# A change to a kernel

A Trainium2 kernel in raw Bass for eight cores. Each change is traced through the code before it is run; then its result is given, and at the end why.

## The inputs

From the reference program:

~~~python
D_MODEL = 2048
BATCH = 8
SEQ = 2048
DEPTH = 1
CHUNK = 64
N_META = 16
E_CONV = D_MODEL // 2
E_SSM = D_MODEL // 2
CONV_WIDTH = 31
SSM_GROUP = 16
SSM_STATE = 64
N_SSM_GROUPS = E_SSM // SSM_GROUP
NORM_EPS = 1e-6
LN_EPS = 1e-5
DT_MIN = 1e-3
DT_MAX = 1e-1
IN_SPLITS = (E_CONV, E_CONV, E_CONV, E_SSM, E_SSM, D_MODEL, D_MODEL)
IN_WIDTH = sum(IN_SPLITS)
kernel_name = "gated_conformer_s5_hybrid_block"
def setup_inputs(seed: int = 0) -> dict:
    key = jax.random.key(seed)
    ks = jax.random.split(key, 24)
    f32 = jnp.float32
    nrm = lambda k, shape, scale: jax.random.normal(k, shape, f32) * scale
    n_idx = jnp.arange(SSM_STATE, dtype=f32)
    lam_re = -0.5 + 0.01 * jax.random.normal(ks[10], (N_SSM_GROUPS, SSM_STATE), f32)
    lam_im = math.pi * n_idx[None, :] + 0.01 * jax.random.normal(ks[11], (N_SSM_GROUPS, SSM_STATE), f32)
    log_step = jax.random.uniform(ks[12], (N_SSM_GROUPS,), f32,
                                  math.log(DT_MIN), math.log(DT_MAX))
    return {
        "x": nrm(ks[0], (BATCH, SEQ, D_MODEL), 1.0),
        "meta": nrm(ks[1], (N_META, D_MODEL), 1.0),
        "norm_g": 1.0 + nrm(ks[2], (D_MODEL,), 0.01),
        "w_in": nrm(ks[3], (D_MODEL, IN_WIDTH), D_MODEL ** -0.5),
        "b_gate": nrm(ks[4], (2 * D_MODEL,), 0.01),
        "dw_w": nrm(ks[5], (CONV_WIDTH, 1, E_CONV), CONV_WIDTH ** -0.5),
        "dw_b": nrm(ks[6], (E_CONV,), 0.01),
        "ln_g": 1.0 + nrm(ks[7], (E_CONV,), 0.01),
        "ln_b": nrm(ks[8], (E_CONV,), 0.01),
        "w_conv": nrm(ks[9], (E_CONV, D_MODEL), E_CONV ** -0.5),
        "lam_re": lam_re,
        "lam_im": lam_im,
        "log_step": log_step,
        "b_re": nrm(ks[13], (N_SSM_GROUPS, SSM_STATE, SSM_GROUP), (2 * SSM_GROUP) ** -0.5),
        "b_im": nrm(ks[14], (N_SSM_GROUPS, SSM_STATE, SSM_GROUP), (2 * SSM_GROUP) ** -0.5),
        "c_re": nrm(ks[15], (N_SSM_GROUPS, SSM_GROUP, SSM_STATE), (2 * SSM_STATE) ** -0.5),
        "c_im": nrm(ks[16], (N_SSM_GROUPS, SSM_GROUP, SSM_STATE), (2 * SSM_STATE) ** -0.5),
        "d_skip": nrm(ks[17], (E_SSM,), 1.0),
        "w_glu": nrm(ks[18], (E_SSM, E_SSM), E_SSM ** -0.5),
        "b_glu": nrm(ks[19], (E_SSM,), 0.01),
        "w_ssm": nrm(ks[20], (E_SSM, D_MODEL), E_SSM ** -0.5),
        "w_out": nrm(ks[21], (D_MODEL, D_MODEL), D_MODEL ** -0.5),
        "final_g": 1.0 + nrm(ks[22], (D_MODEL,), 0.01),
    }
~~~

## The kernel

This version passes the check below. Parts that the changes do not touch are left out, as marked.

~~~python
import math
from contextlib import ExitStack
import numpy as np
import concourse.bass as bass
import concourse.mybir as mybir
from concourse.bass_utils import run_bass_kernel_spmd
F32 = mybir.dt.float32
BF16 = mybir.dt.bfloat16
I32 = mybir.dt.int32
AF = mybir.ActivationFunctionType
ALU = mybir.AluOpType
D = 2048
SEQ = 2048
NM = 16
NCORES = 8
E = 1024
NORM_EPS = 1e-6
LN_EPS = 1e-5
MAGIC = 12582912.0
PI = math.pi
TWO_PI = 2.0 * math.pi
C_V, C_G, C_ZC, C_U, C_ZS, C_GLC, C_GLS = 0, 1024, 2048, 3072, 4096, 5120, 7168
NTILE = 16
NCH = 258
BASE = 16512
TOP = 229368
# ... lines 27 to 31 left out
PRW = 312
class Src:
    def __init__(self, sem, step):
        self.sem, self.step, self.count = sem, step, 0
        self.snap = {}
def _mx(dst, more):
    for k, v in more.items():
        if dst.get(k, 0) < v:
            dst[k] = v
class Buf:
    def __init__(self, home=None, lo=0, hi=0):
        self.home, self.lo, self.hi = home, lo, hi
        self.w, self.r, self.p = {}, {}, {}
        self.on = home is None
        self.dead = False
class Sched:
    def __init__(self):
        self.eng = {}
        self.live = []
    def add_engine(self, name, sem):
        self.eng[name] = dict(src=Src(sem, 1), insts=[], known={})
    def touch(self, b):
        if b.on:
            assert not b.dead, b.home
            return
        b.on = True
        for o in self.live:
            if o.home != b.home and o.lo < b.hi and b.lo < o.hi:
                _mx(b.p, o.w)
                _mx(b.p, o.r)
                _mx(b.p, o.p)
                o.dead = True
        self.live.append(b)
    def op(self, eng, fn, r=(), w=(), a=(), signal=True, src=None, after=()):
        En = self.eng[eng]
        s = src if src is not None else En["src"]
        need = {}
        for b in r:
            self.touch(b)
            _mx(need, b.w if b.w else b.p)
        for b in w:
            self.touch(b)
            _mx(need, b.w)
            _mx(need, b.r)
            _mx(need, b.p)
        for b in a:
            self.touch(b)
            if b.r:
                _mx(b.p, b.w)
                _mx(b.p, b.r)
                b.w, b.r = {}, {}
            _mx(need, b.p)
        for ds, v in after:
            if need.get(ds, 0) < v:
                need[ds] = v
        kn = En["known"]
        waits = []
        for ds, v in sorted(need.items(), key=lambda t: -t[1]):
            if eng == "pe" and ds is En["src"]:
                continue
            if kn.get(ds, 0) >= v:
                continue
            waits.append((ds, v))
        out = []
        for ds, v in waits:
            if kn.get(ds, 0) >= v:
                continue
            out.append((ds.sem, v))
            _mx(kn, ds.snap.get(v, {}))
            kn[ds] = v
        if signal:
            s.count += s.step
            n = s.count
            s.snap[n] = dict(kn)
            if s is En["src"]:
                s.snap[n][s] = n
            sig = (s.sem, s.step)
        else:
            n = s.count + s.step
            sig = None
        En["insts"].append((out, fn, sig))
        for b in r:
            if b.r.get(s, 0) < n:
                b.r[s] = n
        for b in w:
            b.w = {s: n}
            b.p = {s: n}
            b.r = {}
        for b in a:
            if b.w.get(s, 0) < n:
                b.w[s] = n
        return (s, n)
    def wait_all(self, eng, events):
        En = self.eng[eng]
        En["insts"].append(([(s.sem, n) for s, n in events], None, None))
    def emit(self, name, e):
        for waits, fn, sig in self.eng[name]["insts"]:
            for sem, v in waits:
                e.wait_ge(sem, v)
            if fn is None:
                continue
            ins = fn(e)
            if sig is not None:
                ins.then_inc(sig[0], sig[1])
def build():
    nc = bass.Bass("TRN2", target_bir_lowering=False)
    S = Sched()
    def din(name, shape):
        return nc.dram_tensor(name, list(shape), F32, kind="ExternalInput").ap()
# ... lines 141 to 156 left out
    out = nc.dram_tensor("out", [SEQ, D], F32, kind="ExternalOutput").ap()
    scr = nc.dram_tensor("gscr", [20, 128, 2048], BF16).ap()
    wo_b = nc.dram_tensor("wob", [4, 128, 16, 512], BF16).ap()
    wm_b = nc.dram_tensor("wmb", [20, 128, 8, 128], BF16).ap()
# ... lines 161 to 163 left out
    out_t = out.rearrange("(c t) d -> t c d", t=16)
    es = ExitStack()
    with es:
        def sem(name):
            return es.enter_context(nc.semaphore(name))
        for n in ("pe", "act", "dve", "pool", "sp"):
            S.add_engine(n, sem("s_" + n))
        nsrc = [0]
        def dsrc():
            nsrc[0] += 1
            return Src(sem(f"d{nsrc[0]}"), 16)
        esz = {F32: 4, I32: 4, BF16: 2}
        nt = [0]
        class T:
            def __init__(self, name, shape, dt, off):
                nb = esz[dt]
                for s_ in shape[1:]:
                    nb *= s_
                assert off % 32 == 0 and off >= BASE and off + nb <= TOP, (name, off, nb)
                nt[0] += 1
                self.name = f"{name}_{nt[0]}"
                h = nc.alloc_sbuf_tensor_at(self.name, list(shape), dt, offset=off)
                self.ap = h[tuple(slice(None) for _ in shape)]
                self.lo, self.hi = off, off + nb
            def buf(self, lo=None, hi=None):
                return Buf(self.name, self.lo if lo is None else self.lo + lo,
                           self.hi if hi is None else self.lo + hi)
        pst = [es.enter_context(nc.psum_tensor(f"ps{i}", [128, 1024], F32)) for i in range(4)]
        ps2 = [t[:, :] for t in pst]
        ps = [ps2[j // 2][:, (j % 2) * 512:(j % 2 + 1) * 512] for j in range(8)]
        PB = [Buf() for _ in range(8)]
        def act(out_, in_, func, bias=0.0, scale=1.0, accum=None, r=(), w=(), a=()):
            if accum is None:
                return S.op("act", lambda e: e.activation(out=out_, in_=in_, func=func, bias=bias, scale=scale),
                            r, w, a)
            return S.op("act", lambda e: e.activation(out=out_, in_=in_, func=func, bias=bias, scale=scale,
                                                      accum_out=accum), r, w, a)
        def tt(out_, in0, in1, op, r=(), w=(), a=(), eng="dve"):
            return S.op(eng, lambda e: e.tensor_tensor(out=out_, in0=in0, in1=in1, op=op), r, w, a)
        def ts(out_, in0, s1, s2, op0, op1=None, r=(), w=(), a=(), eng="dve"):
            if op1 is None:
                return S.op(eng, lambda e: e.tensor_scalar(out=out_, in0=in0, scalar1=s1, scalar2=None, op0=op0),
                            r, w, a)
            return S.op(eng, lambda e: e.tensor_scalar(out=out_, in0=in0, scalar1=s1, scalar2=s2, op0=op0,
                                                       op1=op1), r, w, a)
        def stt(out_, in0, scalar, in1, op0, op1, r=(), w=(), a=()):
            return S.op("dve", lambda e: e.scalar_tensor_tensor(out=out_, in0=in0, scalar=scalar, in1=in1,
                                                                op0=op0, op1=op1), r, w, a)
        def cp(eng, out_, in_, r=(), w=(), a=()):
            if eng == "act":
                return S.op("act", lambda e: e.copy(out=out_, in_=in_), r, w, a)
            return S.op(eng, lambda e: e.tensor_copy(out=out_, in_=in_), r, w, a)
        def recip(out_, in_, r=(), w=(), a=()):
            return S.op("dve", lambda e: e.reciprocal(out=out_, in_=in_), r, w, a)
        def mm(out_, lhsT, rhs, start, stop, r=(), w=(), signal=False):
            return S.op("pe", lambda e: e.matmul(out_, lhsT, rhs, start=start, stop=stop), r, w, signal=signal)
        def tr(out_, in_, idn, r=(), w=(), signal=False):
            return S.op("pe", lambda e: e.transpose(out_, in_, idn), r, w, signal=signal)
        def dma(q, out_, in_, src, r=(), w=(), a=(), after=()):
            return S.op(q, lambda e: e.dma_start(out=out_, in_=in_), r, w, a, src=src, after=after)
        coff = [CONST0]
        def const(name, shape, dt):
            nb = esz[dt]
            for s_ in shape[1:]:
                nb *= s_
            t = T(name, shape, dt, coff[0])
            coff[0] += (nb + 31) // 32 * 32
            assert coff[0] <= XM0
            return t, t.buf()
# ... lines 233 to 250 left out
        SSQ, _ = const("ssq", [128, 18], F32)
        RST, _ = const("rst", [128, 18], F32)
        SQ4, _ = const("sq4", [128, 4], F32)
        HPI, HPIb = const("hpi", [128, 1], F32)
        LWOFF = coff[0]
        LW = T("lw", [128, 4, 8, 64], F32, LWOFF)
# ... lines 257 to 259 left out
        XM = T("xm", [128, 4, 16, 512], BF16, XM0)
        XMB = [XM.buf((j // 4) * 16384, (j // 4 + 1) * 16384) for j in range(NTILE)]
        XMM = T("xmm", [128, 16, 16], BF16, XM0 + 65536)
        XMMb = XMM.buf()
        U = T("u", [128, 64, 2, 8, 16], BF16, US0)
        UB = [U.buf(q * 2048, (q + 1) * 2048) for q in range(16)]
        YS = T("ys", [128, 8, 2048], BF16, US0)
        YSB = [[YS.buf(b * 4096 + n * 1024, b * 4096 + n * 1024 + 1024) for n in range(4)] for b in range(8)]
        PT = [T(f"pt{i}", [128, 16, 64], F32, D0 + 4096 * i) for i in range(4)]
        PTb = [t.buf() for t in PT]
        WU = [T(f"wu{i}", [128, 16, 512], BF16, D0 + 16384 + 16384 * i) for i in range(2)]
        WUB = [[t.buf(4096 * c, 4096 * c + 4096) for c in range(4)] for t in WU]
        XS = [T(f"xs{i}", [128, 2048], BF16, D0 + 49152 + 4096 * i) for i in range(2)]
        XSb = [t.buf() for t in XS]
        GF = T("gf", [128, 2048], F32, D0 + 57344)
        GFb = GF.buf()
        UM = T("um", [16, 1024], BF16, D0 + 65536)
        UMb = UM.buf()
        UT = T("ut", [128, 32, 16], F32, D0 + 65536 + 2048)
        UTb = UT.buf()
        XT = [T(f"xt{i}", [128, 2048], F32, D0 + 69632 + 8192 * i) for i in range(3)]
        XTb = [t.buf() for t in XT]
        XTs = [dsrc() for _ in range(3)]
        SMP = T("smp", [128, 16, 64], F32, D0 + 94208)
        SMPb = SMP.buf()
        WUs = [[dsrc() for _ in range(4)] for _ in range(2)]
        io = SMP.ap.rearrange("p a b -> p (a b)")[:, 0:256]
        S.op("pool", lambda e: e.iota(io[:, 0:240], [[1, 240]], base=0, channel_multiplier=-1,
                                      allow_small_or_imprecise_dtypes=True), w=(SMPb,))
        ts(IDP.ap, io[:, 0:240], 0.0, None, ALU.is_equal, r=(SMPb,), w=(IDPb,))
        seq = list(range(6)) + ["m"] + list(range(6, NTILE))
        NSEQ = len(seq)
        def load_x(i, after=()):
            if i >= NSEQ:
                return None
            t = seq[i]
            sl = i % 3
            if t == "m":
                return dma("sp", XT[sl].ap[0:16, :], meta, XTs[sl], w=(XTb[sl],))
            return dma("sp", XT[sl].ap, x_t[t], XTs[sl], w=(XTb[sl],), after=after)
        def load_wu(i, c, after=()):
            dma("pool", WU[i].ap[:, 4 * c:4 * c + 4, :], wu_d[i][:, 4 * c:4 * c + 4, :], WUs[i][c],
                w=(WUB[i][c],), after=after)
        G1R = T("g1r", [1, 2048], F32, D0)
        G1Rb = G1R.buf()
        ON1 = T("on1", [1, 128], F32, D0 + 8192)
        ON1b = ON1.buf()
        S.op("dve", lambda e: e.memset(ON1.ap, 1.0), w=(ON1b,))
        dma("sp", G1R.ap, norm_g.unsqueeze(0), dsrc(), w=(G1Rb,))
        ev_x = {0: load_x(0)}
        for c in range(4):
            load_wu(0, c)
        ev_x[1] = load_x(1)
        ev_x[2] = load_x(2, (ev_x[0],))
        dma("sp", PRM.ap, prm_d, dsrc(), w=(PRMb,))
        for n in range(4):
            mm(ps[n], ON1.ap, G1R.ap[:, n * 512:(n + 1) * 512], True, True, r=(ON1b, G1Rb), w=(PB[n],), signal=True)
        cp("act", GF.ap[:, 0:1024], ps2[0], r=(PB[0], PB[1]), a=(GFb,))
        cp("dve", GF.ap[:, 1024:2048], ps2[1], r=(PB[2], PB[3]), a=(GFb,))
        STB = [Buf() for _ in range(18)]
        def norm(i):
            t = seq[i]
            n = 16 if t == "m" else 128
            xt, xs = XT[i % 3].ap[0:n, :], XS[i % 2].ap[0:n, :]
            bx, bs = XTb[i % 3], XSb[i % 2]
            q, rr = SSQ.ap[0:n, i:i + 1], RST.ap[0:n, i:i + 1]
            act(xs, xt, AF.Square, accum=q, r=(bx,), w=(bs, STB[i]))
            act(q, q, AF.Sqrt, bias=NORM_EPS, scale=1.0 / D, r=(STB[i],), w=(STB[i],))
            recip(rr, q, r=(STB[i],), w=(STB[i],))
            stt(xs, xt, rr, GF.ap[0:n, :], ALU.mult, ALU.mult, r=(bx, GFb, STB[i]), w=(bs,))
        tb = [0]
        def trans(i):
            t = seq[i]
            xs, bs = XS[i % 2], XSb[i % 2]
            if t == "m":
                bk = tb[0] % 4
                tb[0] += 1
                pT = ps[bk].bitcast(BF16)
                for k in range(16):
                    tr(pT[:, k * 16:k * 16 + 16], xs.ap[0:16, k * 128:(k + 1) * 128], ident[0:16, 0:16],
                       r=(bs, IDPb), w=(PB[bk],), signal=(k == 15))
                cp("dve", XMM.ap, pT[:, 0:256].rearrange("p (k t) -> p k t", k=16), r=(PB[bk],), w=(XMMb,))
                return
            for h in range(2):
                bk = tb[0] % 4
                tb[0] += 1
                pT = ps[bk].bitcast(BF16)
                for k8 in range(8):
                    k = 8 * h + k8
                    tr(pT[:, k8 * 128:(k8 + 1) * 128], xs.ap[:, k * 128:(k + 1) * 128], ident,
                       r=(bs, IDPb), w=(PB[bk],), signal=(k8 == 7))
                cp("dve" if h == 0 else "act",
                   XM.ap[:, t // 4, 8 * h:8 * h + 8, (t % 4) * 128:(t % 4 + 1) * 128],
                   pT.rearrange("p (k t) -> p k t", k=8), r=(PB[bk],), a=(XMB[t],))
        def xmt(j, k):
            return XM.ap[:, j // 4, k, (j % 4) * 128:(j % 4 + 1) * 128]
        ub = [0]
        def uproj(i, nb):
            t = seq[i]
            bk = 4 + ub[0] % 4
            ub[0] += 1
            n = 16 if t == "m" else 128
            for k in range(16):
                mm(ps[bk][0:n, :], XMM.ap[:, k, :] if t == "m" else xmt(t, k), WU[nb].ap[:, k, :], k == 0, k == 15,
                   r=(XMMb if t == "m" else XMB[t], WUB[nb][k // 4]), w=(PB[bk],), signal=(k == 15))
            if t == "m":
                cp("act", UM.ap[:, nb * 512:(nb + 1) * 512], ps[bk][0:16, :], r=(PB[bk],), a=(UMb,))
                return
            act(U.ap[:, nb * 32:(nb + 1) * 32, t // 8, t % 8, :],
                ps[bk].rearrange("p (g h) -> p g h", h=16), AF.Copy,
                r=(PB[bk],), a=tuple(UB[nb * 8:nb * 8 + 8]))
        def umeta():
            for par in range(2):
                for nb in range(2):
                    bk = 4 + ub[0] % 4
                    ub[0] += 1
                    mm(ps[bk], SEL8.ap[:, par, :], UM.ap[:, nb * 512:(nb + 1) * 512], True, True,
                       r=(SEL8b, UMb), w=(PB[bk],), signal=True)
                    tt(UT.ap, ps[bk].rearrange("p (g h) -> p g h", h=16),
                       MK16.ap.unsqueeze(1).broadcast_to([128, 32, 16]), ALU.mult, r=(PB[bk], MK16b), w=(UTb,))
                    S.op("dve", lambda e, nb=nb, par=par: e.tensor_reduce(
                        out=UTR.ap[:, nb * 32:(nb + 1) * 32, par], in_=UT.ap, axis=mybir.AxisListType.X,
                        op=ALU.add), r=(UTb,), a=(UTRb,))
            cp("dve", UGM.ap, UTR.ap, r=(UTRb,), w=(UGMb,))
        UTR = T("utr", [128, 64, 2], F32, D0 + 94208 + 3584)
        UTRb = UTR.buf()
        assert D0 + 94208 + 3584 + 512 <= TOP
        def consts():
            def iota(ap, pat, base, cm, b, dt_ok=True):
                S.op("pool", lambda e: e.iota(ap, pat, base=base, channel_multiplier=cm,
                                              allow_small_or_imprecise_dtypes=True), w=(b,))
            iota(IOT.ap, [[1, NCH]], 0, 0, IOTb)
            iota(JJ.ap[:, 0:8], [[-1, 8]], 7, 0, JJb)
            iota(JJ.ap[:, 8:16], [[1, 8]], 1, 0, JJb)
            S.op("pool", lambda e: e.memset(HPI.ap, PI / 2.0), w=(HPIb,))
            v = io[:, 0:128]
            iota(v, [[1, 128]], 0, -1, SMPb)
# ... lines 397 to 416 left out
        def params():
            P = PRM.ap
            lre, lim, stp = P[:, 0:64], P[:, 64:128], P[:, 128:192]
            sm = [SMP.ap[:, i, :] for i in range(14)]
            R = (SMPb, PRMb)
            W = (SMPb,)
            are, th, t1, omf, den, nr, cr, ci, t2 = sm[4:13]
            def frac(dst, srcap):
                ts(t1, srcap, MAGIC, MAGIC, ALU.add, ALU.subtract, r=R, w=W)
                tt(dst, srcap, t1, ALU.subtract, r=R, w=W)
# ... lines 427 to 456 left out
            RT = (SMPb, PRMb, bt_, bn)
# ... lines 458 to 491 left out
        WR = [T(f"wr{i}", [128, 16, 128], BF16, D0 + 4096 * i) for i in range(4)]
        WRb = [t.buf() for t in WR]
        WRs = [dsrc() for _ in range(4)]
        GST = [T(f"gst{i}", [128, 2048], BF16, D0 + 16384 + 4096 * i) for i in range(2)]
        GSTb = [t.buf() for t in GST]
        GSTs = [dsrc() for _ in range(2)]
        YST = [T(f"yst{i}", [128, 2, 8, 128], BF16, D0 + 24576 + 4096 * i) for i in range(2)]
        YSTb = [[t.buf(0, 2048), t.buf(2048, 4096)] for t in YST]
        DD = [T(f"dd{i}", [128, 4, 2, 2, 128], BF16, D0 + 32768 + 4096 * i) for i in range(2)]
        DDb = [t.buf() for t in DD]
        PQ = [T(f"pq{i}", [128, 2, NCH], F32, D0 + 40960 + 2080 * i) for i in range(2)]
        PQb = [t.buf() for t in PQ]
        ZZ = [T(f"zz{i}", [128, NCH], F32, D0 + 45120 + 1056 * i) for i in range(2)]
        ZZb = [t.buf() for t in ZZ]
        SS = [T(f"ss{i}", [128, NCH], F32, D0 + 47232 + 1056 * i) for i in range(2)]
        SSb = [t.buf() for t in SS]
        UGo = (D0 + 90592, D0 + 49344)
        UG = [T(f"ug{i}", [128, 4, 2, 129], BF16, UGo[i]) for i in range(2)]
# ... lines 510 to 523 left out
        CS = [T(f"cs{i}", [128, 4, 2, NCH], F32, CSo[i]) for i in range(2)]
        CSb = [t.buf() for t in CS]
        BCT = [T(f"bct{i}", [128, 4, 4, 16], F32, D0 + 92704 + 1024 * i) for i in range(4)]
        BCTb = [t.buf() for t in BCT]
        BCTs = [dsrc() for _ in range(4)]
        MT = [T(f"mt{i}", [128, 4, 8, 16], F32, D0 + 67648 + 2048 * i) for i in range(4)]
        MTb = [t.buf() for t in MT]
# ... lines 531 to 535 left out
        NG = len(gate_m)
        SCRb = [Buf() for _ in range(NG)]
        scr_slot = {gm[0]: i for i, gm in enumerate(gate_m)}
        def load_gate_w(i):
            if i < NG:
                dma("pool", WR[i % 4].ap, wm_d[gate_m[i][0]], WRs[i % 4], w=(WRb[i % 4],))
        pj = [0]
        def gate_unit(i, n):
# ... lines 544 to 549 left out
            for k in range(16):
                mm(ps[bk], WR[sl].ap[:, k, :], XM.ap[:, n, k, :], k == 0, k == 15,
                   r=(WRb[sl],) + tuple(XMB[4 * n:4 * n + 4]), w=(PB[bk],), signal=(k == 15))
                if k == 7:
                    yield
# ... lines 555 to 558 left out
        def gate_halves():
            for i in range(NG):
                for n in range(4):
                    yield from gate_unit(i, n)
                    yield
        fill = gate_halves()
        def pump(n):
            for _ in range(n):
                next(fill, None)
        mb = [0]
        def misc():
            bk = 6 + mb[0] % 2
            mb[0] += 1
            return bk
        def load_bc(q):
            if q < 16:
                dma("sp", BCT[q % 4].ap, bc_d[:, 4 * q:4 * q + 4], BCTs[q % 4], w=(BCTb[q % 4],))
        def lwv(i, q):
            return LW.ap[:, i, :, 4 * q:4 * q + 4].rearrange("p t g -> p g t").unsqueeze(3).broadcast_to(
                [128, 4, 8, 16])
        def bcv(i, q):
            return BCT[q % 4].ap[:, :, i, :].unsqueeze(2).broadcast_to([128, 4, 8, 16])
        def prep_wt(q):
            s = q % 2
            tt(MT[0].ap, lwv(0, q), bcv(0, q), ALU.mult, r=(LWb, BCTb[q % 4]), w=(MTb[0],))
            tt(MT[1].ap, lwv(1, q), bcv(1, q), ALU.mult, r=(LWb, BCTb[q % 4]), w=(MTb[1],))
            tt(WT[s].ap, MT[0].ap, MT[1].ap, ALU.subtract, r=(MTb[0], MTb[1]), w=(WTb[s],))
            ts(CM[s].ap, BCT[q % 4].ap[:, :, 2, :], SGN.ap, None, ALU.mult, r=(BCTb[q % 4], SGNb), w=(CMb[s],))
        def prep_g1(q):
            s = q % 2
            tt(MT[2].ap, lwv(2, q), bcv(2, q), ALU.mult, r=(LWb, BCTb[q % 4]), w=(MTb[2],))
            tt(MT[3].ap, lwv(3, q), bcv(3, q), ALU.mult, r=(LWb, BCTb[q % 4]), w=(MTb[3],))
            tt(G1[s].ap, MT[2].ap, MT[3].ap, ALU.subtract, r=(MTb[2], MTb[3]), w=(G1b[s],))
        def prep_wv(q):
            s = q % 2
            bk = misc()
            pT = ps[bk].bitcast(BF16)
            for g in range(4):
                tr(pT[:, g * 128:(g + 1) * 128], WT[s].ap[:, g].rearrange("p t h -> p (t h)"), ident,
                   r=(WTb[s], IDPb), w=(PB[bk],), signal=(g == 3))
            p3 = pT[:, 0:512].rearrange("p (g n) -> p g n", g=4)
            act(WV[s].ap[:, :, 0:128], p3, AF.Copy, r=(PB[bk],), a=(WVb[s],))
            act(WV[s].ap[:, :, 128:192], p3[:, :, 0:64], AF.Copy, scale=-1.0, r=(PB[bk],), a=(WVb[s],))
        def prep_m7(q):
            s = q % 2
            tt(DM7[s].ap, MK7.ap.unsqueeze(1).broadcast_to([128, 4, 16]),
               PRM.ap[:, PR_D16 + 4 * q:PR_D16 + 4 * q + 4].unsqueeze(2).broadcast_to([128, 4, 16]), ALU.mult,
               r=(MK7b, PRMb), w=(DM7b[s],))
            bk = misc()
            for g in range(4):
                mm(ps[bk][:, g * 16:(g + 1) * 16], WT[s].ap[:, g].rearrange("p t h -> p (t h)"), CM[s].ap[:, g, :],
                   True, True, r=(WTb[s], CMb[s]), w=(PB[bk],), signal=(g == 3))
            tt(M7[s].ap, ps[bk][:, 0:64].rearrange("p (g h) -> p g h", g=4), DM7[s].ap, ALU.add,
               r=(PB[bk], DM7b[s]), w=(M7b[s],))
        def prep_t(q):
            s = q % 2
            bk = misc()
            for t in range(8):
                sh = 7 - t
                mm(ps[bk][:, t * 64:(t + 1) * 64], IDP.ap[:, 16 * sh:16 * sh + 128],
                   M7[s].ap.rearrange("p g h -> p (g h)"), True, True, r=(IDPb, M7b[s]), w=(PB[bk],),
                   signal=(t == 7))
            act(TT[s].ap.rearrange("p g t h -> p t g h"), ps[bk].rearrange("p (t g h) -> p t g h", t=8, g=4), AF.Copy,
                r=(PB[bk],), w=(TTb[s],))
        def prep_g2(q):
            s = q % 2
            bk = misc()
            mm(ps[bk], PERM.ap, G1[s].ap.rearrange("p g t h -> p (g t h)"), True, True, r=(PERMb, G1b[s]),
               w=(PB[bk],), signal=True)
            act(G2[s].ap.rearrange("p g t h -> p (g t h)"), ps[bk], AF.Copy, r=(PB[bk],), w=(G2b[s],))
        def tab_a(q):
            s = q % 2
            for g in range(4):
                act(CS[s].ap[:, g, 0, :], IOT.ap, AF.Copy, scale=OM8.ap[:, 4 * q + g:4 * q + g + 1],
                    r=(IOTb, OM8b), w=(CSb[s],) if g == 0 else (), a=(CSb[s],) if g else ())
        def tab_b(q):
            s = q % 2
            v0, v1 = CS[s].ap[:, :, 0, :], CS[s].ap[:, :, 1, :]
            act(v1, v0, AF.Identity, bias=MAGICT.ap, r=(CSb[s], MAGICb), w=(CSb[s],))
            stt(v1, v1, MAGIC, v0, ALU.subtract, ALU.subtract, r=(CSb[s],), w=(CSb[s],))
        def tab_c(q):
            s = q % 2
            v0, v1 = CS[s].ap[:, :, 0, :], CS[s].ap[:, :, 1, :]
            act(v0, v1, AF.Abs, r=(CSb[s],), w=(CSb[s],))
            act(v1, v1, AF.Sin, scale=-TWO_PI, r=(CSb[s],), w=(CSb[s],))
            act(v0, v0, AF.Sin, bias=HPI.ap, scale=-TWO_PI, r=(CSb[s], HPIb), w=(CSb[s],))
        MAGICT, MAGICb = const2 = (T("magic", [128, 1], F32, LWOFF + 8192), None)
        MAGICb = MAGICT.buf()
        S.op("pool", lambda e: e.memset(MAGICT.ap, MAGIC), w=(MAGICb,))
        def ugt(q):
            s = q % 2
            bk = misc()
            pT = ps[bk].bitcast(BF16)
            for i in range(8):
                tr(pT[:, i * 128:(i + 1) * 128],
                   U.ap[:, 4 * q + i // 2, i % 2].rearrange("p t h -> p (t h)"), ident,
                   r=(UB[q], IDPb), w=(PB[bk],), signal=(i == 7))
            uv = UG[s].ap.rearrange("p g r c -> p (g r) c")
            cp("dve", uv[:, :, 1:129], pT.rearrange("p (i c) -> p i c", i=8), r=(PB[bk],), a=(UGb[s],))
            cp("dve", uv[:, :, 0:1], UGM.ap[:, 4 * q:4 * q + 4, :].rearrange("p g r -> p (g r)").unsqueeze(2),
               r=(UGMb,), a=(UGb[s],))
        def vmm(g):
            s, gi, v = (g // 4) % 2, g % 4, g % 2
            rhs = UG[s].ap[:, gi].rearrange("p r c -> p (r c)")
            mm(ps2[v][:, 0:NCH], WV[s].ap[:, gi, 0:128], rhs, True, True, r=(WVb[s], UGb[s]), w=(PB[2 * v],),
               signal=False)
            mm(ps2[v][:, 512:512 + NCH], WV[s].ap[:, gi, 64:192], rhs, True, True, r=(WVb[s], UGb[s]),
               w=(PB[2 * v + 1],), signal=True)
        def chain(g):
            s, gi, v = (g // 4) % 2, g % 4, g % 2
            pv = ps2[v].rearrange("p (v n) -> p v n", v=2)[:, :, 0:NCH].rearrange("p v (r c) -> p v c r", r=2)
            tt(PQ[v].ap.rearrange("p v (c r) -> p v c r", r=2), pv,
               CS[s].ap[:, gi].rearrange("p v (c r) -> p v c r", r=2), ALU.mult,
               r=(PB[2 * v], PB[2 * v + 1], CSb[s]), w=(PQb[v],))
            tt(ZZ[v].ap, PQ[v].ap[:, 0, :], PQ[v].ap[:, 1, :], ALU.add, r=(PQb[v],), w=(ZZb[v],))
            S.op("dve", lambda e: e.tensor_tensor_scan(
                out=SS[v].ap, data0=R8.ap[:, g:g + 1].broadcast_to([128, NCH]), data1=ZZ[v].ap, initial=0.0,
                op0=ALU.mult, op1=ALU.add), r=(R8b, ZZb[v]), w=(SSb[v],))
# ... lines 677 to 695 left out
        def btr(b, par):
            ys = b % 2
            bk = misc()
            pT = ps[bk].bitcast(BF16)
            for t in range(8):
                tr(pT[:, t * 128:(t + 1) * 128], YST[ys].ap[:, par, t, :], ident, r=(YSTb[ys][par], IDPb),
                   w=(PB[bk],), signal=(t == 7))
            cp("dve" if par == 0 else "act", YS.ap[:, b, par * 1024:(par + 1) * 1024], pT, r=(PB[bk],),
               w=(YSB[b][2 * par], YSB[b][2 * par + 1]))
        consts()
        par = params()
        norm(0)
        ev_x[3] = load_x(3)
        load_wu(1, 0, (ev_x[3],))
        norm(1)
        ev_x[4] = load_x(4)
        order = ["T0", "N2", "T1", "N3"]
        b_after = {8: 1, 9: 1, 10: 2, 11: 2, 12: 2, 13: 2, 14: 1, 15: 2}
        nbu = 0
        for i in range(NSEQ):
            order += [f"A{i}"]
            for _ in range(b_after.get(i, 0)):
                order += [f"B{nbu}"]
                nbu += 1
            if i + 2 < NSEQ:
                order += [f"T{i + 2}"]
            if i + 4 < NSEQ:
                order += [f"N{i + 4}"]
        order += [f"B{i}" for i in range(nbu, NSEQ)]
        for o in order:
            i = int(o[1:])
            if o[0] == "N":
                norm(i)
                ev_x[i + 3] = load_x(i + 3)
                if i + 3 in (5, 7, 9):
                    load_wu(1, (i + 3 - 3) // 2, (ev_x[i + 3],))
            elif o[0] == "T":
                trans(i)
            elif o[0] == "A":
                uproj(i, 0)
                if i >= 7:
                    next(par, None)
                    next(par, None)
                if i == 12:
                    for q in range(4):
                        load_bc(q)
                if i == NSEQ - 2:
                    prep_wt(0)
                    tab_a(0)
                if i == NSEQ - 1:
                    tab_b(0)
                    prep_wv(0)
            else:
                uproj(i, 1)
                if i == 7:
                    umeta()
                if i == nbu:
                    for i_ in range(4):
                        load_gate_w(i_)
# ... lines 755 to 764 left out
        WB = [T("wb0", [128, 16, 512], BF16, D0 + 82272), T("wb1", [128, 16, 512], BF16, D0 + 32768),
              T("wb2", [128, 16, 512], BF16, D0 + 49152), T("wb3", [128, 16, 512], BF16, D0 + 82272)]
        WBb = [t.buf() for t in WB]
        WBs = [dsrc() for _ in range(3)]
        wb_src = [wg_d[0], wg_d[1], wv_d[0], wv_d[1]]
        def load_wb(i):
            dma("pool", WB[i].ap, wb_src[i], WBs[i % 3], w=(WBb[i],))
# ... lines 772 to 824 left out
        A = T("a", [128, 128, 16, 8], BF16, D0)
        AB = [A.buf(b * 4096, (b + 1) * 4096) for b in range(8)]
        AT = [[A.buf(nb * 16384, (nb + 1) * 16384) for _ in range(NTILE)] for nb in range(2)]
        WGL = T("wgl", [128, 8, 1024], BF16, D0 + 65536)
        WGLb = WGL.buf()
        dma("pool", WGL.ap, wglu_d, dsrc(), w=(WGLb,))
        bank8 = [0]
        def nb8():
            bank8[0] += 1
            return bank8[0] % 8
        def tok_unit(wt, wb_, j, bk):
            for k in range(16):
                mm(ps[bk], xmt(j, k), wt.ap[:, k, :], k == 0, k == 15, r=(XMB[j], wb_), w=(PB[bk],),
                   signal=(k == 15))
        def av(nb, j):
            return A.ap[:, nb * 64:(nb + 1) * 64, j, :]
        VM = T("vm", [16, 2, 1024], BF16, LWOFF)
        VMb = VM.buf()
        def meta_unit(which, wt, wb_, nb, bk):
            for k in range(16):
                mm(ps[bk][0:16, :], XMM.ap[:, k, :], wt.ap[:, k, :], k == 0, k == 15, r=(XMMb, wb_), w=(PB[bk],),
                   signal=(k == 15))
            dst = VM.ap[:, which, nb * 512:(nb + 1) * 512]
            if which == 0:
                act(dst, ps[bk][0:16, :], AF.Tanh, scale=0.5, r=(PB[bk],), a=(VMb,))
            else:
                stt(dst, VM.ap[:, 0, nb * 512:(nb + 1) * 512], 1.0, ps[bk][0:16, :], ALU.add, ALU.mult,
                    r=(PB[bk], VMb), w=(VMb,))
        casts = [("w", 0, i) for i in range(10)] + [("o", n, h) for n in range(4) for h in range(2)]
        casts += [("w", 1, i) for i in range(10)]
        def cast(ev):
            if not casts:
                return
            k_, p_, q_ = casts.pop(0)
            if k_ == "o":
                dma("pool", wo_b[p_][:, 8 * q_:8 * q_ + 8, :], wo_d[p_][:, 8 * q_:8 * q_ + 8, :], dsrc(),
                    w=(WODb[p_][q_],), after=(ev,))
            else:
                dma("pool", wm_b[10 * p_ + q_], (wcv_d if p_ else wss_d)[6 + q_], dsrc(), w=(WMDb[10 * p_ + q_],),
                    after=(ev,))
        for nb in range(2):
            meta_unit(0, WB[nb], WBb[nb], nb, nb8())
            for j in range(NTILE):
                bk = nb8()
                tok_unit(WB[nb], WBb[nb], j, bk)
                if nb == 1 and j >= 3 and j % 2 == 1:
                    cast((S.eng["pe"]["src"], S.eng["pe"]["src"].count))
                act(av(nb, j), ps[bk].rearrange("p (g h) -> p g h", h=8), AF.Tanh, scale=0.5, r=(PB[bk],),
                    w=(AT[nb][j],))
            if nb == 0:
                load_wb(3)
        def v_unit(nb, j, bk):
            tok_unit(WB[2 + nb], WBb[2 + nb], j, bk)
            if j % 2 == 1:
                cast((S.eng["pe"]["src"], S.eng["pe"]["src"].count))
            stt(av(nb, j), av(nb, j), 1.0, ps[bk].rearrange("p (g h) -> p g h", h=8), ALU.add, ALU.mult,
                r=(PB[bk],), w=(AT[nb][j],), a=tuple(AB[4 * nb:4 * nb + 4]))
        WTC = [T(f"wtc{i}", [128, 16, 48], BF16, LWOFF + 5120 + 1536 * i) for i in range(2)]
        WTCb = [t.buf() for t in WTC]
        WTCs = [dsrc() for _ in range(2)]
        WC = [T(f"wc{i}", [128, 16, 3, 128], BF16, D0 + 32768 + 12288 * i) for i in range(2)]
        WCb = [[t.buf(6144 * h, 6144 * h + 6144) for h in range(2)] for t in WC]
        AG = [T(f"ag{i}", [128, 8, 130], BF16, D0 + 57344 + 2080 * i) for i in range(2)]
        AGb = [t.buf() for t in AG]
        CO = T("co", [128, 8, 16, 128], BF16, D0)
        COb = [CO.buf(b * 4096, (b + 1) * 4096) for b in range(8)]
        CNb = [CO.buf(b * 4096, (b + 1) * 4096) for b in range(8)]
        GG = T("gg", [128, 8, 512], BF16, D0 + 81920)
        GGb = [GG.buf(m * 1024, m * 1024 + 1024) for m in range(8)]
        TMP = [T(f"tmp{i}", [128, 512], BF16, D0 + 81920 + 1024 * i) for i in range(4)]
        TMPb = [t.buf() for t in TMP]
        AMT = T("amt", [128, 64, 8], F32, D0 + 61504)
        AMTb = AMT.buf()
        AMR = T("amr", [128, 128], F32, D0 + 63552)
        AMRb = AMR.buf()
        DWB = T("dwb", [128, 1024], F32, LWOFF)
        DWBb = DWB.buf()
        LST = T("lst", [128, 16, 2, 6], F32, LWOFF + 4096)
        LSTb = LST.buf()
        LMV = T("lmv", [128, 16, 2], F32, LWOFF + 4864)
        LMVb = LMV.buf()
        LRS = T("lrs", [128, 2, 16], F32, LWOFF + 4992)
        LRSb = LRS.buf()
        def load_wtc(b):
            if b < 8:
                dma("pool", WTC[b % 2].ap, wtc_d[:, 16 * b:16 * b + 16, :], WTCs[b % 2], w=(WTCb[b % 2],))
        def build_wc(b, h):
            if b >= 8:
                return
            s = b % 2
            wv_ = WTC[s].ap[:, 8 * h:8 * h + 8, :]
            tt(WC[s].ap[:, 8 * h:8 * h + 8].rearrange("p g o (t h) -> p g (o t) h", h=8),
               wv_.unsqueeze(3).broadcast_to([128, 8, 48, 8]),
               MK8H.ap.unsqueeze(1).unsqueeze(1).broadcast_to([128, 8, 48, 8]), ALU.mult,
               r=(WTCb[s], MK8Hb), w=(WCb[s][h],))
            if h == 1:
                load_wtc(b + 2)
        def ameta():
            for nb in range(2):
                bk = 2 * nb
                mm(ps[bk], SEL16.ap, VM.ap[:, 1, nb * 512:(nb + 1) * 512], True, True, r=(SEL16b, VMb),
                   w=(PB[bk],), signal=True)
                tt(AMT.ap, ps[bk].rearrange("p (g h) -> p g h", h=8),
                   MK8.ap.unsqueeze(1).broadcast_to([128, 64, 8]), ALU.mult, r=(PB[bk], MK8b), w=(AMTb,))
                S.op("dve", lambda e, nb=nb: e.tensor_reduce(
                    out=AMR.ap[:, nb * 64:(nb + 1) * 64], in_=AMT.ap, axis=mybir.AxisListType.X, op=ALU.add),
                    r=(AMTb,), a=(AMRb,))
            cp("dve", AGM.ap, AMR.ap, r=(AMRb,), w=(AGMb,))
        cb = [0]
        def cbank():
            cb[0] += 1
            return cb[0] % 4
        fb = [0]
        def fbank():
            fb[0] += 1
            return 4 + fb[0] % 4
        def conv_tr(b, h):
            sl = h % 2
            bk = cbank()
            pT = ps[bk].bitcast(BF16)
            for i in range(8):
                tr(pT[:, i * 128:(i + 1) * 128], A.ap[:, 16 * b + 8 * h + i].rearrange("p t h -> p (t h)"), ident,
                   r=(AB[b], IDPb), w=(PB[bk],), signal=(i == 7))
            cp("act", AG[sl].ap[:, :, 2:130], pT.rearrange("p (g c) -> p g c", g=8), r=(PB[bk],), a=(AGb[sl],))
            cp("act", AG[sl].ap[:, :, 1:2], AGM.ap[:, 16 * b + 8 * h:16 * b + 8 * h + 8].unsqueeze(2), r=(AGMb,),
               a=(AGb[sl],))
# ... lines 951 to 965 left out
        def stats(t, h):
            S.op("dve", lambda e: e.bn_stats(out=LST.ap[:, t, h, :], in_=CO.ap[:, 4 * h:4 * h + 4, t, :]),
                 r=tuple(COb[4 * h:4 * h + 4]), a=(LSTb,))
        def glu_unit(n, m):
            bk = fbank()
            for k in range(8):
                mm(ps[bk], WGL.ap[:, k, m * 128:(m + 1) * 128], YS.ap[:, k, n * 512:(n + 1) * 512], k == 0, k == 7,
                   r=(WGLb, YSB[k][n]), w=(PB[bk],), signal=(k == 7))
            act(GG.ap[:, m, :], ps[bk], AF.Tanh, bias=BLH.ap[:, m:m + 1], scale=0.5, r=(PB[bk], BLHb), w=(GGb[m],))
        def glu_fin(n, m):
            y = YS.ap[:, m, n * 512:(n + 1) * 512]
            stt(y, GG.ap[:, m, :], 1.0, y, ALU.add, ALU.mult, r=(GGb[m],), w=(YSB[m][n],))
        ZRo = [90112, 94208, 65536, 69632, 73728, 77824]
        ZR = [T(f"zr{i}", [128, 16, 128], BF16, D0 + o) for i, o in enumerate(ZRo)]
        ZRb = [t.buf() for t in ZR]
        ZRs = [dsrc() for _ in ZRo]
        zslot = [0, 1, 2, 3, 4, 5, 0, 1] + [2, 3, 4, 5, 0, 1, 0, 1]
        def load_z(i):
            if i < 16:
                s = zslot[i]
                dma("pool", ZR[s].ap, wm_d[i], ZRs[s], w=(ZRb[s],))
        tmpn = [0]
        def z_unit(i, n, dst, dstB):
            bk = fbank()
            s = zslot[i]
            for k in range(16):
                mm(ps[bk], ZR[s].ap[:, k, :], XM.ap[:, n, k, :], k == 0, k == 15,
                   r=(ZRb[s],) + tuple(XMB[4 * n:4 * n + 4]), w=(PB[bk],), signal=(k == 15))
            tp = tmpn[0] % 4
            tmpn[0] += 1
            act(TMP[tp].ap, ps[bk], AF.Silu, r=(PB[bk],), w=(TMPb[tp],))
            m = i % 8
            y = dst.ap[:, m, n * 512:(n + 1) * 512]
            tt(y, y, TMP[tp].ap, ALU.mult, r=(TMPb[tp],), w=(dstB[m][n],))
# ... lines 1000 to 1007 left out
        for i in range(2):
            S.op("pool", lambda e, i=i: e.memset(AG[i].ap[:, :, 0:1], 0.0), w=(AGb[i],))
        def fill_glu():
            for n in range(4):
                for m in range(8):
                    yield glu_unit(n, m)
                for m in range(8):
                    glu_fin(n, m)
        def fill_zs():
            for i in range(2, 6):
                load_z(i)
            for i in range(8):
                for n in range(4):
                    yield z_unit(i, n, YS, YSB)
                if i + 6 < 12:
                    load_z(i + 6)
                for _ in range(2):
                    cast((S.eng["pe"]["src"], S.eng["pe"]["src"].count))
        def fill_v1():
            for j in range(NTILE):
                yield v_unit(1, j, fbank())
        def fill_3b():
            yield from fill_v1()
            load_z(0)
            load_z(1)
            yield from fill_glu()
            yield from fill_zs()
        gen = fill_3b()
        def fillg(n):
            for _ in range(n):
                next(gen, None)
        fillg(1)
        ameta()
        dma("sp", DWB.ap, dw_b.partition_broadcast(128), dsrc(), w=(DWBb,))
        build_wc(1, 0)
        build_wc(1, 1)
        conv_tr(0, 0)
        def conv_block(b, n1, n2, n3, n4):
            conv_tr(b, 1)
            fillg(n1)
            conv_mm(b, 0)
            build_wc(b + 2, 0)
            fillg(n2)
            if b < 7:
                conv_tr(b + 1, 0)
            fillg(n3)
            conv_mm(b, 1)
            build_wc(b + 2, 1)
            fillg(n4)
        for b in range(4):
            if b < 3:
                conv_block(b, 1, 1, 1, 1)
            else:
                conv_block(b, 2, 2, 2, 2)
        for b in range(4, 6):
# ... lines 1063 to 1072 left out
        for t in range(16):
            S.op("dve", lambda e, t=t: e.bn_aggr(out=LMV.ap[:, t, :], in_=LST.ap[:, t]), r=(LSTb,), a=(LMVb,))
        rs_, nm_ = LRS.ap[:, 0, :], LRS.ap[:, 1, :]
        fillg(3)
# ... lines 1077 to 1079 left out
        for t in range(16):
            ts(CO.ap[:, :, t, :], CO.ap[:, :, t, :], rs_[:, t:t + 1], nm_[:, t:t + 1], ALU.mult, ALU.add,
               r=tuple(COb) + (LRSb,), a=tuple(CNb))
        fillg(5)
        YC = T("yc", [128, 8, 2048], BF16, D0)
        YCB = [[YC.buf(b * 4096 + n * 1024, b * 4096 + n * 1024 + 1024) for n in range(4)] for b in range(8)]
        def yc_tr(b, h):
            bk = cbank()
            pT = ps[bk].bitcast(BF16)
            for t in range(8):
                tr(pT[:, t * 128:(t + 1) * 128], CO.ap[:, b, 8 * h + t, :], ident, r=(CNb[b], IDPb), w=(PB[bk],),
                   signal=(t == 7))
            return pT, bk
# ... lines 1093 to 1099 left out
        for _ in gen:
            pass
        GR = [T(f"gr{i}", [128, 2048], BF16, D0 + 57344 + 4096 * i) for i in range(4)]
        GRb = [t.buf() for t in GR]
        GRs = [dsrc() for _ in range(4)]
        GRh = [dsrc() for _ in range(4)]
        MW = [T(f"mw{i}", [128, 8, 128], BF16, D0 + 73728 + 2048 * i) for i in range(4)]
        MWb = [t.buf() for t in MW]
        MWs = [dsrc() for _ in range(4)]
        MA = [T(f"ma{i}", [128, 512], F32, D0 + 86016 + 2048 * i) for i in range(4)]
        MAb = [t.buf() for t in MA]
# ... lines 1111 to 1115 left out
        def load_gw(wm_i):
            s = grn[0] % 4
            grn[0] += 1
            dma("pool", GR[s].ap.rearrange("p (k n) -> p k n", k=16), wm_d[wm_i], GRs[s], w=(GRb[s],))
            return s
        def load_gr(wm_i):
            s = grn[0] % 4
            grn[0] += 1
            i = scr_slot[wm_i]
            dma("sp", GR[s].ap, scr[i], GRh[s], r=(SCRb[i],), w=(GRb[s],))
            return s
        def load_mw(src):
            s = mwn[0] % 4
            mwn[0] += 1
            dma("pool", MW[s].ap, src, MWs[s], w=(MWb[s],))
            return s
        def zc_phase():
            for i in range(8, 16):
                for n in range(4):
                    z_unit(i, n, YC, YCB)
                if i < 10:
                    load_z(i + 4)
                elif 12 <= i < 14:
                    load_z(i + 2)
                if i >= 11 and len(w4) < 2:
                    j = len(w4)
                    w4.append([load_gw(16 + j), load_gw(32 + j), load_mw(wcv_d[j]), load_mw(wss_d[j])])
        w4 = []
        zc_phase()
        while len(w4) < 2:
            j = len(w4)
            w4.append([load_gw(16 + j), load_gw(32 + j), load_mw(wcv_d[j]), load_mw(wss_d[j])])
        def pmm(w_, wb_, src, srcB, n, bk):
            for k in range(8):
                mm(ps[bk], w_.ap[:, k, :], src.ap[:, k, n * 512:(n + 1) * 512], k == 0, k == 7,
                   r=(wb_, srcB[k][n]), w=(PB[bk],), signal=(k == 7))
        for j in range(6):
            sc_, ss_, wc_, ws_ = w4[j]
            for n in range(4):
                tn = (j * 4 + n) % 2
                for which, sl in ((0, sc_), (1, ss_)):
                    bk = nb8()
                    gw = GR[sl].ap.rearrange("p (k n) -> p k n", k=16)
                    for k in range(16):
                        mm(ps[bk], gw[:, k, :], XM.ap[:, n, k, :], k == 0, k == 15,
                           r=(GRb[sl],) + tuple(XMB[4 * n:4 * n + 4]), w=(PB[bk],), signal=(k == 15))
                    bc_ = 16 * which + j
# ... lines 1163 to 1173 left out
        WO = [T("wo0", [128, 16, 512], BF16, XM0 + 40960), T("wo1", [128, 16, 512], BF16, US0),
# ... lines 1175 to 1177 left out
        def load_wo(n, h):
            dma("sp", WO[n].ap[:, 8 * h:8 * h + 8, :], wo_b[n][:, 8 * h:8 * h + 8, :], WOs[n][h],
                r=(WODb[n][h],), w=(WOb[n][h],))
        MV = [T(f"mv{i}", [128, 8, 128], BF16, D0 + 73728 + 2048 * i) for i in range(4)]
# ... lines 1182 to 1185 left out
        def prefetch(i):
            if i < len(work):
                kind, j = work[i]
                s = i % 4
                pend.append((load_gr(32 + j if kind == "s" else 16 + j), s))
                d = j - 6 if kind == "s" else j + 4
                dma("sp", MV[s].ap, wm_b[d], MVs[s], r=(WMDb[d],), w=(MVb[s],))
# ... lines 1193 to 1217 left out
        FG = T("fg", [128, 2048], F32, LWOFF)
# ... lines 1219 to 1226 left out
        JK = T("jk", [128, 2048], BF16, D0 + 94208)
        JKb = JK.buf()
        STF = [Buf() for _ in range(16)]
        final = []
        def load_x5(t):
            if t < NTILE:
                dma("sp", X5[t % 3].ap, x_t[t], X5s[t % 3], w=(X5b[t % 3],))
        for t in range(3):
            load_x5(t)
        def mt(k, t):
            if k < 6:
                return M0.ap[:, k, t * 128:(t + 1) * 128], M0B[k][t // 4]
            return M1.ap[:, k - 6, t * 128:(t + 1) * 128], M1B[k - 6][t // 4]
# ... lines 1240 to 1255 left out
        def o_unit(t, n):
            bk = nb8()
            for k in range(16):
                l_, lb = mt(k, t)
                mm(ps[bk], l_, WO[n].ap[:, k, :], k == 0, k == 15, r=(lb, WOb[n][k // 8]), w=(PB[bk],),
                   signal=(k == 15))
            sl = slice(n * 512, (n + 1) * 512)
            stt(H5[t % 3].ap[:, sl], ps[bk], 0.5, X5[t % 3].ap[:, sl], ALU.mult, ALU.add,
                r=(PB[bk], X5b[t % 3]), w=(H5b[t % 3][n],))
        def o_fin(t):
            s = t % 3
            h = H5[s].ap
            q, rr = SSQ.ap[:, t:t + 1], RST.ap[:, t:t + 1]
            act(JK.ap, h, AF.Square, accum=q, r=tuple(H5b[s]), w=(JKb, STF[t]))
            act(q, q, AF.Sqrt, bias=NORM_EPS, scale=1.0 / D, r=(STF[t],), w=(STF[t],))
            recip(rr, q, r=(STF[t],), w=(STF[t],))
            stt(h, h, rr, FG.ap, ALU.mult, ALU.mult, r=(STF[t], FGb), w=tuple(H5b[s]))
            final.append(dma("sp", out_t[t], h, H5s[s], r=tuple(H5b[s])))
            load_x5(t + 3)
# ... lines 1275 to 1289 left out
                def _(e):
                    S.emit("sp", e)
                @block.tensor
                def _(e):
                    S.emit("pe", e)
                @block.scalar
                def _(e):
                    S.emit("act", e)
                @block.vector
                def _(e):
                    S.emit("dve", e)
                @block.gpsimd
                def _(e):
                    S.emit("pool", e)
    return nc
def layouts(p):
    w_in = p["w_in"]
    def blocks(w, c0, nblk, n):
        k = w.shape[0] // 128
        return np.ascontiguousarray(
            w[:, c0:c0 + nblk * n].reshape(k, 128, nblk, n).transpose(2, 1, 0, 3))
# ... lines 1311 to 1326 left out
    prm[:, PR_D16:PR_D16 + 64] = np.tile(p["d_skip"].reshape(64, 16).T, (8, 1))
# ... lines 1328 to 1345 left out
_PARAMS = ["meta", "norm_g", "w_in", "b_gate", "dw_w", "dw_b", "ln_g", "ln_b", "w_conv", "lam_re", "lam_im",
           "log_step", "b_re", "b_im", "c_re", "c_im", "d_skip", "w_glu", "b_glu", "w_ssm", "w_out", "final_g"]
def kernel(**inputs):
    xs = np.ascontiguousarray(np.asarray(inputs["x"], dtype=np.float32))
    params = layouts({k: np.ascontiguousarray(np.asarray(inputs[k], dtype=np.float32)) for k in _PARAMS})
    nc = build()
    in_maps = []
    for c in range(NCORES):
        m = dict(params)
        m["x"] = xs[c]
        in_maps.append(m)
    res = run_bass_kernel_spmd(nc, in_maps, core_ids=list(range(NCORES)))
    return np.stack([np.asarray(r["out"], dtype=np.float32) for r in res.results], axis=0)
~~~

## The check

Each version is built for the chip and then run in the instruction-level simulator with its race detector on. The run must end, and the outputs must be finite and agree with the reference within bounds. A version can fail by a data race, a semaphore race, a deadlock, NaN or inf, wrong values, a read of memory that it has not written, or a refusal by the build. The simulator fills memory that was never written with NaN and refuses most reads of bytes that still belong to an earlier tile.

## Change 1, to the kernel above

~~~diff
--- before.py
+++ after.py
@@ -188,8 +188,8 @@
             def buf(self, lo=None, hi=None):
                 return Buf(self.name, self.lo if lo is None else self.lo + lo,
                            self.hi if hi is None else self.lo + hi)
-        pst = [es.enter_context(nc.psum_tensor(f"ps{i}", [128, 1024], F32)) for i in range(4)]
-        ps2 = [t[:, :] for t in pst]
+        pst = [es.enter_context(nc.psum_tensor(f"ps{i}", [128, 2048], F32)) for i in range(2)]
+        ps2 = [t[:, h * 1024:(h + 1) * 1024] for t in pst for h in range(2)]
         ps = [ps2[j // 2][:, (j % 2) * 512:(j % 2 + 1) * 512] for j in range(8)]
         PB = [Buf() for _ in range(8)]
         def act(out_, in_, func, bias=0.0, scale=1.0, accum=None, r=(), w=(), a=()):
@@ -317,13 +317,17 @@
         cp("act", GF.ap[:, 0:1024], ps2[0], r=(PB[0], PB[1]), a=(GFb,))
         cp("dve", GF.ap[:, 1024:2048], ps2[1], r=(PB[2], PB[3]), a=(GFb,))
         STB = [Buf() for _ in range(18)]
+        DT0 = 7
         def norm(i):
             t = seq[i]
             n = 16 if t == "m" else 128
             xt, xs = XT[i % 3].ap[0:n, :], XS[i % 2].ap[0:n, :]
             bx, bs = XTb[i % 3], XSb[i % 2]
             q, rr = SSQ.ap[0:n, i:i + 1], RST.ap[0:n, i:i + 1]
-            act(xs, xt, AF.Square, accum=q, r=(bx,), w=(bs, STB[i]))
+            if i >= DT0:
+                act(pst[0][:, :], xt, AF.Square, accum=q, r=(bx,), w=tuple(PB[0:4]) + (STB[i],))
+            else:
+                act(xs, xt, AF.Square, accum=q, r=(bx,), w=(bs, STB[i]))
             act(q, q, AF.Sqrt, bias=NORM_EPS, scale=1.0 / D, r=(STB[i],), w=(STB[i],))
             recip(rr, q, r=(STB[i],), w=(STB[i],))
             stt(xs, xt, rr, GF.ap[0:n, :], ALU.mult, ALU.mult, r=(bx, GFb, STB[i]), w=(bs,))
@@ -351,6 +355,12 @@
                 cp("dve" if h == 0 else "act",
                    XM.ap[:, t // 4, 8 * h:8 * h + 8, (t % 4) * 128:(t % 4 + 1) * 128],
                    pT.rearrange("p (k t) -> p k t", k=8), r=(PB[bk],), a=(XMB[t],))
+        XTR = [dsrc() for _ in range(4)]
+        def trans_dma(i):
+            t = seq[i]
+            S.op("act", lambda e: e.dma_start_transpose(
+                out=XM.ap[:, t // 4, :, (t % 4) * 128:(t % 4 + 1) * 128], in_=XS[i % 2].ap),
+                 (XSb[i % 2],), (XMB[t],), src=XTR[i % 4])
         def xmt(j, k):
             return XM.ap[:, j // 4, k, (j % 4) * 128:(j % 4 + 1) * 128]
         ub = [0]
@@ -717,8 +727,10 @@
             for _ in range(b_after.get(i, 0)):
                 order += [f"B{nbu}"]
                 nbu += 1
-            if i + 2 < NSEQ:
+            if i + 2 < DT0:
                 order += [f"T{i + 2}"]
+            if DT0 <= i + 3 < NSEQ:
+                order += [f"T{i + 3}"]
             if i + 4 < NSEQ:
                 order += [f"N{i + 4}"]
         order += [f"B{i}" for i in range(nbu, NSEQ)]
@@ -730,7 +742,10 @@
                 if i + 3 in (5, 7, 9):
                     load_wu(1, (i + 3 - 3) // 2, (ev_x[i + 3],))
             elif o[0] == "T":
-                trans(i)
+                if i >= DT0:
+                    trans_dma(i)
+                else:
+                    trans(i)
             elif o[0] == "A":
                 uproj(i, 0)
                 if i >= 7:
~~~

### Trace

**Step 1. The diff, hunk by hunk.**
- Hunk 1: four PSUM tensors of `[128, 1024]` F32 become two of `[128, 2048]`. `ps2` becomes four slices of 1024 columns, while `ps` and `PB` keep their formulas.
- Hunk 2: `DT0 = 7`. For i >= 7 the Square in `norm` writes `pst[0][:, :]` under `PB[0:4]` and `STB[i]`, and no longer writes `xs`.
- Hunk 3: adds four DMA sources `XTR` and `trans_dma`, a transposing DMA from the ACT queue, `XS[i % 2]` to a 3-D slice of `XM`.
- Hunk 4: T0 to T6 keep their place; T7 onward are placed one trip earlier.
- Hunk 5: dispatches T for i >= 7 to `trans_dma`.

**Step 2. PSUM views.** Each tensor holds 2048*4 = 8192 bytes per partition, so two fill 16 KiB, the same total as before.
- The comprehension yields t0[0:1024], t0[1024:2048], t1[0:1024], t1[1024:2048].
- `ps[0]` starts at column 0, `ps[1]` at 512, `ps[2]` at 1024, `ps[3]` at 1536, and `ps[4]` at 0 of the second tensor. Each begins on a 2 KiB bank and spans one.
- Every `PB[j]` therefore still names exactly one bank.
- `ps[bk].bitcast(BF16)` was already applied to an offset slice for odd j, and even offsets such as 1024 halve cleanly to whole elements.
- `ps2[v].rearrange("p (v n) -> p v n", v=2)` splits 1024 contiguous columns; only the row stride differs. `ps2[v][:, 512:512 + NCH]` is columns 512 to 769 of the slice, inside its second bank.

**Step 3. Is the Square's PSUM output legal?** Input is `XT` F32 in SBUF and output is F32 in PSUM, 2048 elements, over banks 0 to 3. The Trainium skill's PSUM page lets ScalarE write 4-byte dtypes there, and 2048 is under the 4K free limit that its ScalarE page gives for PSUM. The skill states that one instruction may read several banks; for a ScalarE write over four banks it makes no such statement. The one-bank limit is stated for matmul outputs. The addresses are contiguous in one tensor, which explains hunk 1. The partition count is right too: `seq[6]` is "m", so i = 7 gives t = 6 and every i >= 7 has n = 128.

**Step 4. Does the Square collide with PE or DVE in banks 0 to 3?** The T trips take banks from `tb[0] % 4`: T0 0,1; T1 2,3; T2 0,1; T3 2,3; T4 0,1; T5 2,3; T6 0.
- N7 is appended at i = 3, after T5. Its `w=tuple(PB[0:4])` collects writers and readers: the DVE and ACT evacuations of T4 and T5. These waits close it against PE, since those copies waited for PE.
- T6 at i = 4 transposes into bank 0 with `w=(PB[bk],)`, so PE waits for N7's ACT count.
- N8 then needs T6's DVE copy, found in `PB[0].r`.
- Through N16 the only printed users of banks 0 to 3 are these Squares, each waiting on ACT's own source for the previous one.
- `uproj` and `umeta` use `4 + ub[0] % 4`, and `prep_wv` uses bank 6 or 7.
- `vmm` later writes `PB[2*v]` and `PB[2*v+1]` and inherits N16's event. `params` is partly left out; any bank it names goes through the same `PB` objects if tracked.
- The junk squares are never read: later matmuls into those banks use start=True, transposes overwrite, and `accum=q` carries the needed sum.

**Step 5. What was lost with `bs` in the Square's `w`?** The Square used to wait for the old reader of XS. Now the first writer is `stt(xs, xt, rr, ...)` with `w=(bs,)`, which gathers `bs.w`, `bs.r` and `bs.p` itself. It also reads `STB[i]`, so it follows Square, Sqrt and reciprocal. XT is still recorded as read by both ACT and DVE, so the next `load_x` waits for both. Every byte of XS is written by stt before the DMA reads it.

**Step 6. Order list by hand.**
- i = 3: A3, T5, N7 (`i + 3 = 6` is below DT0).
- i = 4: A4, T6, T7, N8. XS[1] was written by N7 and T7 reads it. N8 writes XS[0] after T6 read it.
- i = 5: A5, T8, N9. N9 writes XS[1], whose reader is T7.
- i = 12: T15, N16.
- i = 13: A13, B's, T16. At i = 14, 17 fails `< NSEQ`.
- Each of T0 to T16 appears once, after its N and before its A. B indices start at 0 in trip 8 and stay behind A.

Would N9 overwrite XS[1] while DMA T7 still reads it? `b.r[XTR[3]] = 16` is in `XSb[1]`, and stt waits for it. Full count 16 is required, as the DMA page demands. Closed by `_mx(need, b.r)`.

**Step 7. `trans_dma` on the ACT queue.** The positional arguments match `op(eng, fn, r, w, ...)`, with `src=XTR[i % 4]` stepping by 16. The read of `XSb` makes ACT wait for stt's DVE count; stt is emitted earlier and needs no later ACT instruction, so no cycle forms. `t` and `i` are locals of each call, so late binding does no harm.

For semaphore sharing, T7, T11 and T15 use `XTR[3]`. T11 needs stt(11), which waits for T9; T9 needs stt(9), which waits for T7's full count. Two transfers on one semaphore never overlap. `snap[n] = dict(kn)` records what ACT knew at issue, which still holds at completion.

**Step 8. Consumers.** `uproj` reads `XMB[t]`, whose `w` is now `{XTR: n}`, so PE waits for the full 16, 32 or 48. XM bytes of T7 (t = 6) are tile group 1, columns 256 to 383; T5 (t = 5) and T8 (t = 7) touch other columns. Later reuse of XM, for example `WO`, and of XS, by `WU`-region successors, passes through `touch`, which merges `o.w` and `o.r`, XTR events included.

**Step 9. Is the transposing DMA legal and right?** It is HWDGE from ACT, bf16, 128 partitions (a multiple of 16), with an SBUF destination. Slice starts are multiples of 256 bytes above `XM0`, which `off % 32 == 0` aligns. All transposes issue from ACT, so there is one descriptor stream; no other transposing DMA is printed, nor any remote write. Input is [128, 2048] and output [128, 16, 128]. The required result is out[p, k, t] = in[t, 128k + p], exactly what the PE path stored at `xs.ap[:, k*128:(k+1)*128]`. The Trainium skill does not say how this builder maps a 2-D source to a 3-D destination; the block reading is the natural one, and total sizes agree. This stays open as the main risk.

**Step 10. Counts.** Four more semaphores are added. Printed sources, 28 casts included, come to roughly a hundred, below the 256 on the core, of which some are reserved. No SBUF is added.

**Step 11. Weighing.** No unordered access, wait cycle or unwritten read follows from the printed lines. The riskiest new access is the DMA read of XS against the next stt, closed by stt's `w=(bs,)` wait on XTR. The residual risks are the builder's acceptance of the 3-D transpose and the four-bank ScalarE output. The forecast is a pass.

Verdict before the run: it passes the check (chance of passing: 77 in 100).

### Result

The version passed the check. It also gave the right result on a Trainium2 chip.

## Why change 1 passed

A near version failed with a semaphore race:

~~~text
SemaphoreRace: Activation (I-10156) increments semaphore 118:d14 from 16 to 32 and is not ordered after PE (I-722)'s wait for it >= 16, which can be met by Activation (I-10147) (incremented it to 16) and also by this update: on hardware the wait may pass after either.
~~~

From that version to this one:

~~~diff
--- before.py
+++ after.py
@@ -356,10 +356,10 @@
                    XM.ap[:, t // 4, 8 * h:8 * h + 8, (t % 4) * 128:(t % 4 + 1) * 128],
                    pT.rearrange("p (k t) -> p k t", k=8), r=(PB[bk],), a=(XMB[t],))
-        XTR = dsrc()
+        XTR = [dsrc() for _ in range(4)]
         def trans_dma(i):
             t = seq[i]
             S.op("act", lambda e: e.dma_start_transpose(
                 out=XM.ap[:, t // 4, :, (t % 4) * 128:(t % 4 + 1) * 128], in_=XS[i % 2].ap),
-                 (XSb[i % 2],), (XMB[t],), src=XTR)
+                 (XSb[i % 2],), (XMB[t],), src=XTR[i % 4])
         def xmt(j, k):
             return XM.ap[:, j // 4, k, (j % 4) * 128:(j % 4 + 1) * 128]
~~~

The weakest place is the reuse of a semaphore by `trans_dma`. The message gives the rule: an increment must be ordered after an earlier wait that it could also meet, or after the increments that this wait counts.

In the near version all transposes step one source. T7 raises it to 16. PE waits for 16 before T7's matmuls in A7. T8, appended in trip 5, raises it to 32 before anything makes ACT wait for A7 or for T7's increment. The message names this pair: the first increment of the source, to 16, is T7's and the second, from 16 to 32, is T8's, and PE waits for 16 on it only for T7's tile, in A7.

With `src=XTR[i % 4]`, the next user of T7's semaphore is T11, appended in trip 8. A7, in trip 7, ends with `act(U.ap[...], ps[bk]...)`, which reads `PB[bk]`, so ACT waits for PE's signalled last matmul. That matmul follows PE's wait, and T11 follows that ACT wait in ACT's stream. In general, Ti is used by Ai in trip i, and T(i+4) is issued in trip i+1. The stt waits are covered too: stt(9) waits for T7, and T11 waits for the later DVE count of stt(11).

The trace in hindsight. The forecast was right, and step 7 tested the deciding risk. Step 7 shows that T7 and T11 never overlap through stt(9), T9 and stt(11). That is true, and because it orders T11's increment after T7's, it makes both DVE's wait and PE's wait for 16 safe; the ACT evacuation of A7 covers PE's wait a second way. Step 11 names the XS overwrite as the riskiest access and passes over this one. One remark in step 2 is false, though harmless: a bitcast from F32 to BF16 doubles an element offset such as 1024, it does not halve it, so every offset stays whole. Step 9 left the 3-D destination mapping open, and step 3 the four-bank ScalarE write; the check settles both in the simulator, and the correct chip result supports both on trn2. Step 4 partly leans on left-out lines of `params`.

To carry over. When DMAs in flight take turns on a few semaphores, check for each reuse that the next increment is ordered after the increments that the earlier waits count, or after every engine's wait on the earlier count, the consumer's included; either order is enough.
